# A change to a kernel

A Trainium2 kernel in raw Bass. Each change is traced through the code before it is run; then its result is given, and at the end why.

## The inputs

From the reference program:

~~~python
D_MODEL = 1024
BATCH = 1
SEQ = 256
DEPTH = 2
N_SELF = DEPTH // 2
N_CROSS = DEPTH - N_SELF
N_DENSE = (DEPTH + 1) // 2
N_MOE = DEPTH // 2
CONV_WIDTH = 3
N_HEADS = 16
HEAD_DIM = D_MODEL // N_HEADS
BLOCK_Q = 128
D_FF = 2816
D_FF_EXPERT = 2816
N_EXPERTS = 8
TOP_K = 2
RMS_EPS = 1e-6
kernel_name = "yoco_shortconv_stickbreaking_moe"
_drawn_inputs = setup_inputs
def setup_inputs(seed: int = 0) -> dict:
    key = jax.random.key(seed)
    ks = jax.random.split(key, 16)
    f32 = jnp.float32
    d = D_MODEL
    def nrm(k, shape, fan_in):
        return jax.random.normal(k, shape, f32) * (fan_in ** -0.5)
    def gain(k, shape):
        return 1.0 + 0.02 * jax.random.normal(k, shape, f32)
    return {
        "x": jax.random.normal(ks[0], (BATCH, SEQ, d), f32),
        "g_mix": gain(ks[1], (DEPTH, d)),
        "g_ffn": gain(ks[2], (DEPTH, d)),
        "g_final": gain(ks[3], (d,)),
        "a_w_in": nrm(ks[4], (N_SELF, d, 3 * d), d),
        "a_conv_w": nrm(ks[5], (N_SELF, CONV_WIDTH, d), CONV_WIDTH),
        "a_w_out": nrm(ks[6], (N_SELF, d, d), d),
        "g_kv": gain(ks[7], (d,)),
        "w_kv": nrm(ks[8], (d, 2 * d), d),
        "b_w_q": nrm(ks[9], (N_CROSS, d, d), d),
        "b_w_o": nrm(ks[10], (N_CROSS, d, d), d),
        "ffn_w_gu": nrm(ks[11], (N_DENSE, d, 2 * D_FF), d),
        "ffn_w_down": nrm(ks[12], (N_DENSE, D_FF, d), D_FF),
        "moe_w_router": nrm(ks[13], (N_MOE, d, N_EXPERTS), d),
        "moe_w_gu": nrm(ks[14], (N_MOE, N_EXPERTS, d, 2 * D_FF_EXPERT), d),
        "moe_w_down": nrm(ks[15], (N_MOE, N_EXPERTS, D_FF_EXPERT, d), D_FF_EXPERT),
    }
def setup_inputs(seed=0):
    import zlib
    import numpy as np
    out = dict(_drawn_inputs(seed))
    spreads = {}
    factors = {}
    for name, (base, spread) in spreads.items():
        noise = np.random.default_rng([zlib.crc32(name.encode()), seed]).standard_normal(out[name].shape)
        drawn = base * np.exp(spread * noise) if base else spread * noise
        out[name] = __import__('jax').numpy.asarray(drawn.astype(out[name].dtype))
    for name, factor in factors.items():
        out[name] = (out[name] * factor).astype(out[name].dtype)
    return out
~~~

## The kernel

This version passes the check below. Parts that the changes do not touch are left out, as marked.

~~~python
from contextlib import ExitStack
import concourse.bass as bass
from concourse import mybir
F32 = mybir.dt.float32
F32R = mybir.dt.float32r
I32 = mybir.dt.int32
ALU = mybir.AluOpType
ACT = mybir.ActivationFunctionType
AX = mybir.AxisListType
P = 128
SEQ = 256
D = 1024
KT = D // P
TT = SEQ // P
F = 2816
FC = 256
STEPS = F // FC
NH = 16
HD = D // NH
NE = 8
EPS = 1e-6
UNIT = 2048
HALF = UNIT // 2
RAW = 11
SPLIT = 6
CONV = 3
MAX_ITEMS = NE + 3
U_WIN = 0
# ... lines 29 to 32 left out
U_Q = U_K + 4
U_WO = U_Q + 4
U_MOE = U_WO + 4
ITEM_UNITS = 3 * STEPS
# ... lines 37 to 46 left out
def slot_of(u):
    return SLOTS_STATIC[u] if u < U_MOE else SLOTS_MOE[(u - U_MOE) % RAW]
# ... lines 49 to 53 left out
def lin(reg, by, const):
    return const + by * reg if isinstance(reg, int) else reg * by + const
ITEM_ORDER = [("gu", 0, 0), ("gu", 0, 1)]
for _j in range(1, STEPS):
    ITEM_ORDER += [("gu", _j, 0), ("gu", _j, 1), ("down", _j - 1, 0)]
ITEM_ORDER += [("down", STEPS - 1, 0)]
# ... lines 60 to 67 stand in the diff
        return j if j in (0, STEPS - 1) else None
    return j + 1 if kind == "down" and j < STEPS - 2 else None
def trunk(nc, x_in, g_mix, g_ffn, g_final, w_in, conv_w, w_out, g_kv, w_kv, w_q, w_o,
          ffn_gu, ffn_down, w_router, moe_gu, moe_down, out):
    with ExitStack() as ctx:
        def sb(name, shape, dt=F32):
            return ctx.enter_context(nc.sbuf_tensor(name, shape, dt))
        def sem(name):
            return ctx.enter_context(nc.semaphore(name))
        raw = sb("raw", [P, RAW * UNIT])
# ... lines 78 to 80 left out
        xq = sb("xq", [P, TT, D])
        hT_hi = sb("hT_hi", [P, TT, KT, P], F32R)
        hT_lo = sb("hT_lo", [P, TT, KT, P], F32R)
        mix_hi = sb("mix_hi", [P, UNIT], F32R)
        mix_lo = sb("mix_lo", [P, UNIT], F32R)
        hTf = sb("hTf", [P, 2, 512])
        act_sb = sb("act_sb", [P, 2, FC])
        actT_hi = sb("actT_hi", [P, 2, FC], F32R)
        actT_lo = sb("actT_lo", [P, 2, FC], F32R)
        ident = sb("ident", [P, P])
        neg_upto = sb("neg_upto", [P, P], F32R)
        neg_all = sb("neg_all", [P, P], F32R)
        before = sb("before", [P, P])
        ones = sb("ones", [P, P])
        iota = sb("iota", [P, P])
# ... lines 96 to 99 left out
        onehotT = sb("onehotT", [P, TT, P], F32R)
        vecT = sb("vecT", [P, 64])
        small = sb("small", [P, 640])
        taken = [0]
        def cut(n, *shape):
            at = taken[0]
            taken[0] += n
            v = small[:, at:at + n]
            if len(shape) == 2:
                v = v.rearrange("p (a b) -> p a b", a=shape[0])
            return v
        eps_col = cut(1)
        ssq, std, rstd = cut(10, 5, 2), cut(10, 5, 2), cut(10, 5, 2)
# ... lines 113 to 119 stand in the diff
        over, overpos = cut(8), cut(8)
        overhot = cut(24, 3, 8)
        item_pos, item_gate = cut(24, 2, 12), cut(24, 2, 12)
        pos_now, gate_now = cut(2), cut(2)
        table = cut(4)
        score, expo = cut(16, 2, 8), cut(16, 2, 8)
        scr8 = cut(24, 3, 8)
        iota_i = sb("iota_i", [P, P], I32)
        table_i = sb("table_i", [P, 4], I32)
        rw = sb("rw", [P, KT, NE])
        rw_hi = sb("rw_hi", [P, KT * NE + P], F32R)
        rw_lo = sb("rw_lo", [P, KT * NE + P], F32R)
# ... lines 132 to 135 left out
        conv_b = raw[:, 10 * UNIT + 512:10 * UNIT + 1024].rearrange("p (c n) -> p c n", c=2)
        vrows = raw[0:64, 8 * UNIT:8 * UNIT + P]
# ... lines 138 to 143 stand in the diff
        qT = xq[:, :, :].rearrange("p a b -> p (a b)").rearrange("p (c n) -> p c n", c=KT)
        hflat_hi = hT_hi[:, :, :, :].rearrange("p a b c -> p (a b c)")
# ... lines 146 to 152 left out
        y_hi, y_lo = hflat_hi[:, D:2 * D], hflat_lo[:, D:2 * D]
        mixT_hi = mix_hi[:, :].rearrange("p (c n) -> p c n", c=KT)
# ... lines 155 to 160 stand in the diff
        def gain_of(which, quarter_bank):
            at = GAIN[which] + 4 * quarter_bank
            return vecT[:, at:at + 4].unsqueeze(2).to_broadcast([P, 4, P])
# ... lines 164 to 171 stand in the diff
        diag_done = sem("diag_done")
        tr_done = sem("tr_done")
        hm_done, hh_done, ht_done = sem("hm_done"), sem("hh_done"), sem("ht_done")
        c_copied, conv_done, ch_done, cl_done = sem("c_copied"), sem("conv_done"), sem("ch_done"), sem("cl_done")
        silu_done, act_done = sem("silu_done"), sem("act_done")
        at_done, ah_done, al_done = sem("at_done"), sem("ah_done"), sem("al_done")
        kq_copied, v_copied = sem("kq_copied"), sem("v_copied")
        z_done, l_done, m_done = sem("z_done"), sem("l_done"), sem("m_done")
# ... lines 180 to 186 stand in the diff
        xg_ps, xg_done = sem("xg_ps"), sem("xg_done")
        oneh_done, onehT_ps, onehT_done = sem("oneh_done"), sem("onehT_ps"), sem("onehT_done")
        yh_done, yl_done, sc_done, comb_done = sem("yh_done"), sem("yl_done"), sem("sc_done"), sem("comb_done")
        out_done, tap_done = sem("out_done"), sem("tap_done")
# ... lines 191 to 202 left out
        def _(sp):
            def load(u, src, reg=0, units=0):
# ... lines 205 to 212 left out
                else:
                    n = src.shape[1]
                    dst = slot(s).rearrange("p (k n) -> p k n", k=n)
                    for g in range(2):
                        part = slice(g * n // 2, (g + 1) * n // 2)
# ... lines 218 to 230 stand in the diff
                for c in range(3):
# ... lines 232 to 237 stand in the diff
            load(U_FFN + 3, gu_src(ffn_gu[0], 1, 1))
            load(U_FFN + 4, rows_src(ffn_down[0], 0))
# ... lines 240 to 250 left out
            for k in range(4):
                load(U_WO + k, rows_src(w_o[0], k))
# ... lines 253 to 259 stand in the diff
            with sp.Fori(1, NE) as i:
                item(moe_gu[0][i], moe_down[0][i], i)
            sp.wait_ge(tbl_done, 1)
            items = sp.value_load(table_i[0:1, 0:1], min_val=NE, max_val=MAX_ITEMS)
# ... lines 264 to 268 left out
            sp.dma_start(xq[:, 0, :], g_final.rearrange("(a n) -> a n", a=1).to_broadcast([P, D])).then_inc(gf_in, 16)
            for t in range(TT):
                sp.wait_ge(out_done, t + 1)
                sp.dma_start(out[0, t * P:(t + 1) * P, :], x[:, t]).then_inc(out_s, 16)
            sp.wait_ge(out_s, 16 * TT)
# ... lines 274 to 302 stand in the diff
            pool.drain()
# ... lines 304 to 313 stand in the diff
                    act.activation(whi[:, ring(at)], slot(s)[:, h * HALF:(h + 1) * HALF],
                                   ACT.Copy).then_inc(hi_done, 1)
            def square(n, t, scratch):
                act.activation(scratch, x[:, t], ACT.Square, accum_out=ssq[:, n, t:t + 1])
                act.drain()
            def deviation(n):
                act.activation(std[:, n], ssq[:, n], ACT.Sqrt, bias=eps_col, scale=1.0 / D).then_inc(std_done, 1)
            def h_quarter(n, q, reg=0, to=hT_hi):
                act.wait_ge(hm_done, lin(reg, 2, n + 1))
                act.activation(to[:, q // 2, 4 * (q % 2):4 * (q % 2) + 4, :],
                               hTf[:, n % 2, :].rearrange("p (k n) -> p k n", k=4), ACT.Copy).then_inc(hh_done, 1)
            def silu(gate_up_unit, bank, buf, scale, reg=0, units=0):
                act.wait_ge(half_used, lin(reg, 2 * units, 2 * gate_up_unit + 2))
                act.activation(act_sb[:, buf, :], ps[:, bank, 0:FC], ACT.Silu, scale=scale).then_inc(silu_done, 1)
            def act_high(n, bank, buf, reg=0, tiles=0):
                act.wait_ge(at_done, lin(reg, tiles, n + 1))
                act.activation(actT_hi[:, buf, :], ps[:, bank, 0:FC], ACT.Copy).then_inc(ah_done, 1)
            def conv_high(m, reg=0):
# ... lines 332 to 343 stand in the diff
            split(U_WIN + 1)
            split(U_WIN + 2)
# ... lines 346 to 361 left out
            act.wait_ge(x_ready, 4)
            square(1, 1, xq[:, 1])
# ... lines 364 to 369 stand in the diff
                split(U_FFN + 3, r, 3, 1)
                for b in range(TT):
# ... lines 372 to 424 left out
            def out_high(k):
                act.wait_ge(o_copied, 2 * k + 2)
                act.activation(mixT_hi[:, 2 * k:2 * k + 2, :], oT[:, 2 * k:2 * k + 2, :], ACT.Copy).then_inc(oh_done, 1)
            for r in range(KT + 1):
# ... lines 429 to 431 left out
                    attention_weights(r - 1)
                if 1 <= r <= 3:
# ... lines 434 to 441 stand in the diff
            square(3, 0, xq[:, 0])
            for q in range(2):
                h_quarter(16 + q, q)
            act.wait_ge(x_ready, 12)
            square(3, 1, xq[:, 1])
            for q in range(2, 4):
# ... lines 448 to 454 stand in the diff
            for t in range(TT):
                act.activation(expo[:, t], logits[:, t], ACT.Exp, bias=nmax[:, t:t + 1]).then_inc(expo_done, 1)
# ... lines 457 to 472 stand in the diff
            items = act.value_load(table_i[0:1, 0:1], min_val=NE, max_val=MAX_ITEMS)
            with act.Fori(0, items) as i:
                for n in range(3, ITEM_UNITS + 3):
                    kind, j, part = ITEM_ORDER[n - 3]
                    if kind == "gu" and part == 1:
                        silu(U_MOE + n - 3, 4 + j % 2, j % 2, rstd_slot, i, ITEM_UNITS)
                    if kind == "gu" and part == 1 and j == 1:
                        act.wait_ge(onehT_ps, i + 1)
                        act.activation(onehotT[:, :, :].rearrange("p a b -> p (a b)"), ps[:, 3, 0:2 * P],
                                       ACT.Copy).then_inc(onehT_done, 1)
# ... lines 483 to 510 stand in the diff
                                      ALU.subtract).then_inc(lo_done, 1)
            def inverse(n):
                dve.wait_ge(std_done, n + 1)
                dve.reciprocal(rstd[:, n], std[:, n]).then_inc(rstd_done, 1)
# ... lines 515 to 523 left out
            def scale_quarter(n, bank, gain, q, reg=0, tr=0):
                dve.wait_ge(tr_done, lin(reg, 2, tr + 1))
                if n >= 2:
                    dve.wait_ge(ht_done, lin(reg, 2, n - 1))
                dve.tensor_tensor(hTf[:, n % 2, :].rearrange("p (k n) -> p k n", k=4),
                                  ps[:, bank, :].rearrange("p (k n) -> p k n", k=4), gain_of(gain, q % 2),
                                  ALU.mult).then_inc(hm_done, 1)
            def low_quarter(n, q, reg=0, to=(hT_hi, hT_lo)):
                dve.wait_ge(hh_done, lin(reg, 2, n + 1))
                k = 4 * (q % 2)
                dve.tensor_tensor(to[1][:, q // 2, k:k + 4, :], hTf[:, n % 2, :].rearrange("p (k n) -> p k n", k=4),
                                  to[0][:, q // 2, k:k + 4, :], ALU.subtract).then_inc(ht_done, 1)
            def quarter_pair(n, tr, q0, gain, to=(hT_hi, hT_lo)):
                for q in (q0, q0 + 1):
                    scale_quarter(n + q, q, gain, q, tr=tr + q)
                for q in (q0, q0 + 1):
                    low_quarter(n + q, q, to=to)
# ... lines 541 to 581 left out
            def gate_b(m, reg=0):
                dve.wait_ge(half_used, lin(reg, 6, 6 * m + 6))
                dve.tensor_tensor(conv_a, conv_a, ps[:, 6, :].rearrange("p (c n) -> p c n", c=2),
                                  ALU.mult).then_inc(conv_done, 1)
            def conv_low(m, reg=0):
                dve.wait_ge(ch_done, lin(reg, 1, m + 1))
# ... lines 588 to 601 stand in the diff
            rows(1)
# ... lines 603 to 611 stand in the diff
                split(U_WIN + 4, r, 3)
                gate_b(0, r)
                split(U_WIN + 5, r, 3)
                conv_low(0, r)
                dve.drain()
# ... lines 617 to 625 left out
            quarter_pair(4, 4, 0, "ffn0")
            split(U_FFN + 1)
# ... lines 628 to 633 stand in the diff
                for b in range(TT):
                    mult(b, 4 + b, b, rstd[:, 1, b:b + 1], r, TT)
# ... lines 636 to 688 left out
            def out_low(k):
                dve.wait_ge(oh_done, k + 1)
                dve.tensor_tensor(mixT_lo[:, 2 * k:2 * k + 2, :], oT[:, 2 * k:2 * k + 2, :],
                                  mixT_hi[:, 2 * k:2 * k + 2, :], ALU.subtract).then_inc(ol_done, 1)
            for r in range(KT + 2):
# ... lines 694 to 700 left out
                if 1 <= r <= 3:
                    split(U_WO + r - 1)
# ... lines 703 to 719 stand in the diff
            for t in range(TT):
                dve.tensor_scalar(logits[:, t], ps[:, 7, NE * t:NE * (t + 1)], rstd[:, 3, t:t + 1], None, ALU.mult)
            dve.drain()
# ... lines 723 to 730 left out
            dve.drain()
            dve.tensor_reduce(rank, pair_gt, AX.X, ALU.add)
            dve.drain()
            dve.tensor_scalar(sel, rank, 1.5, None, ALU.is_lt).then_inc(sel_done, 1)
# ... lines 735 to 746 stand in the diff
                dve.drain()
                for t in range(TT):
# ... lines 749 to 762 stand in the diff
            dve.tensor_scalar(over, ps[:, 7, 2 * NE:3 * NE], P + 0.5, None, ALU.is_gt)
            dve.drain()
# ... lines 765 to 784 left out
            dve.drain()
# ... lines 786 to 796 stand in the diff
            last.then_inc(yl_done, 1)
            split(U_MOE + 2)
            dve.wait_ge(tbl_done, 1)
            items = dve.value_load(table_i[0:1, 0:1], min_val=NE, max_val=MAX_ITEMS)
            with dve.Fori(0, items) as i:
                for n in range(3, ITEM_UNITS + 3):
                    kind, j, part = ITEM_ORDER[n - 3]
                    if kind == "gu" and part == 1:
                        mult(ACT_FFN + j, 4 + j % 2, j % 2, rstd_slot, i, STEPS)
# ... lines 806 to 831 stand in the diff
        def _(pe):
# ... lines 833 to 836 left out
            def half(at, reg=0, units=0):
                pe.wait_ge(lo_done, lin(reg, 2 * units, at + 1))
# ... lines 839 to 849 stand in the diff
                            last = product(ps[:, bank, c * SEQ:(c + 1) * SEQ].rearrange("p (t n) -> p t n", t=TT),
                                           weights(r0 + 256 * k + P * c, P),
# ... lines 852 to 859 stand in the diff
                                            ends[0] and h == 0, ends[1] and h == 1)
                    last.then_inc(half_used, 1)
# ... lines 862 to 865 left out
            def k_rows_last(units, left, before_last):
                halves = [(2 * u + h, kt0 + h, first and h == 0) for u, kt0, first in units for h in range(2)]
                for t in range(TT):
                    for n, (at, kt, first) in enumerate(halves):
                        end = n == len(halves) - 1
                        if end and t == 1:
                            before_last()
                        last = rows_product(half(at), left(kt, t), (2 * t, 2 * t + 1), first, end)
                        if t == 1:
                            last.then_inc(half_used, 1)
                        elif end:
                            last.then_inc(y0_done, 1)
            def gate_up(ua, tokens, banks, reg=0, units=0):
                for part in range(2):
                    for h in range(2):
                        r0 = half(2 * (ua + part) + h, reg, units)
                        for t in range(tokens):
                            for k in range(2):
                                kt = 4 * part + 2 * h + k
                                last = product(ps[:, banks[t], :], (hT_hi[:, t, kt, :], hT_lo[:, t, kt, :]),
                                               weights(r0 + 512 * k, 512), first=(kt == 0), last=(kt == KT - 1))
                        last.then_inc(half_used, 1)
            def mix_left(kt, t):
# ... lines 889 to 902 stand in the diff
                    last = pe.matmul(ps[:, 3, t * P:(t + 1) * P], ones[:, :], onehot[:, t, :], start=True, stop=True)
                last.then_inc(rrow_ps, 1)
            def act_transposes(n, bank, buf, reg=0, tiles=0):
                pe.wait_ge(act_done, lin(reg, tiles, n + 1))
# ... lines 907 to 923 stand in the diff
                to_cols(U_WIN + 1, 5, r, 3)
# ... lines 925 to 1022 left out
            def weighted_values(c):
                pe.wait_ge(p_done, c + 1)
                for h in range(2):
                    rows = slice(HD * h, HD * (h + 1))
                    cols = slice((2 * c + h) * HD, (2 * c + h + 1) * HD)
                    pe.matmul(ps[rows, Z_BANK[c], 0:SEQ], vtok[:, 0, cols], wpart[c % 2][:, h, 0:SEQ], start=True,
                              stop=False, skip_group_check=True)
# ... lines 1030 to 1038 stand in the diff
            scores(1)
            queries(2)
            for r in range(1, KT + 2):
# ... lines 1042 to 1046 left out
                    scores(r + 1)
                if r == 2:
# ... lines 1049 to 1059 stand in the diff
                if kt % 4 == 0:
                    pe.wait_ge(ht_done, 16 + 3 + kt // 4)
# ... lines 1062 to 1086 left out
            def gather_transposes(item):
                for q in range(2):
                    pe.wait_ge(xg_done, item * 2 + (q + 1))
                    for k in range(4):
                        last = pe.transpose(ps[:, 2 + q, k * P:(k + 1) * P], hTf[:, q, k * P:(k + 1) * P], ident[:, :])
                    last.then_inc(tr_done, 1)
            def expert_down(j, i):
                pe.wait_ge(al_done, i * STEPS + (ACT_FFN + j + 1))
                k_rows(U_MOE + ITEM_ORDER.index(("down", j, 0)), 0,
# ... lines 1096 to 1108 stand in the diff
            gather_transposes(0)
            pe.wait_ge(tbl_done, 1)
            items = pe.value_load(table_i[0:1, 0:1], min_val=NE, max_val=MAX_ITEMS)
            with pe.Fori(0, items) as i:
                pe.wait_ge(ht_done, i * 2 + (HT_NORMS + 2))
# ... lines 1114 to 1135 stand in the diff
                    if j < STEPS - 1:
                        act_transposes(ACT_FFN + j, 6 + j % 2, j % 2, i, STEPS)
# ... lines 1138 to 1155 left out
~~~

## The check

Each version is built for the chip and then run in the instruction-level simulator with its race detector on. The run must end, and the outputs must be finite and agree with the reference within bounds. A version can fail by a data race, a semaphore race, a deadlock, NaN or inf, wrong values, a read of memory that it has not written, or a refusal by the build. The simulator fills memory that was never written with NaN and refuses most reads of bytes that still belong to an earlier tile.

## Change 1, to the kernel above

~~~diff
--- before.py
+++ after.py
@@ -60,8 +60,9 @@
 ACT_FFN = TT * STEPS
 TR_NORMS = 4 * 4
 HT_NORMS = 5 * 4
+FIRST_QUARTERS = (0, 2, 1, 3)
 Z_BANK = [4, 6, 2, 4, 6, 2, 4, 6]
-SCATTER_BANK = (2, 3, 0, 1)
+SCATTER_BANK = (2, 0)
 def tile_after(n):
     kind, j, part = ITEM_ORDER[n]
     if kind == "gu" and part == 1:
@@ -113,7 +114,6 @@
         rstd_slot = cut(1)
         logits, ismax, nmax = cut(16, 2, 8), cut(2), cut(2)
         rank, sel, gate, den, rden = cut(16, 2, 8), cut(16, 2, 8), cut(16, 2, 8), cut(2), cut(2)
-        posm = cut(16, 2, 8)
         tap_now = cut(6, 3, 2)
         pair_gt, pair_eq = (cut(128).rearrange("p (t a b) -> p t a b", t=TT, a=NE) for _ in range(2))
         lower8 = cut(64, 8, 8)
@@ -138,6 +138,7 @@
         ATT = 7 * UNIT
         lpart = [raw[:, ATT + 768 * b:ATT + 768 * (1 + b)].rearrange("p (h n) -> p h n", h=2) for b in range(2)]
         wpart = [raw[:, ATT + 768 * (2 + b):ATT + 768 * (3 + b)].rearrange("p (h n) -> p h n", h=2) for b in range(2)]
+        g_row = raw[:, 5 * UNIT:5 * UNIT + D]
         oT = raw[:, 6 * UNIT:7 * UNIT].rearrange("p (c n) -> p c n", c=KT)
         kT = raw[:, 9 * UNIT:10 * UNIT].rearrange("p (c n) -> p c n", c=KT)
         vtok = raw[:, 10 * UNIT:11 * UNIT].rearrange("p (s n) -> p s n", s=TT)
@@ -155,6 +156,8 @@
         mixT_lo = mix_lo[:, :].rearrange("p (c n) -> p c n", c=KT)
         xs_hi = mix_hi[:, :].rearrange("p (a n) -> p a n", a=TT)
         xs_lo = mix_lo[:, :].rearrange("p (a n) -> p a n", a=TT)
+        def two(row):
+            return row.rearrange("p (a n) -> p a n", a=2)
         ps = ctx.enter_context(nc.psum_tensor("ps", [P, 8, 512], F32))
         GAIN = {"mix0": 0, "mix1": 8, "ffn0": 16, "ffn1": 24, "kv": 32}
         TAP = 40
@@ -164,8 +167,9 @@
         raw_in = [sem(f"raw_in{s}") for s in range(RAW)]
         hi_done, lo_done = sem("hi_done"), sem("lo_done")
         half_used = sem("half_used")
-        x_in_s, vec_in, rw_in, gf_in, out_s = sem("x_in"), sem("vec_in"), sem("rw_in"), sem("gf_in"), sem("out_s")
-        const_done = sem("const_done")
+        x_in_s, vec_in, rw_in, gr_in, gf_in, out_s = (
+            sem("x_in"), sem("vec_in"), sem("rw_in"), sem("gr_in"), sem("gf_in"), sem("out_s"))
+        ident_done, const_done = sem("ident_done"), sem("const_done")
         vecT_ps, vecT_done = sem("vecT_ps"), sem("vecT_done")
         y0_done, x_ready = sem("y0_done"), sem("x_ready")
         std_done, rstd_done, rrow_ps, rrow_done = sem("std_done"), sem("rstd_done"), sem("rrow_ps"), sem("rrow_done")
@@ -180,7 +184,7 @@
         lh_done, ll_done, s_done = sem("lh_done"), sem("ll_done"), sem("s_done")
         p_done, o_done, o_copied = sem("p_done"), sem("o_done"), sem("o_copied")
         oh_done, ol_done = sem("oh_done"), sem("ol_done")
-        xs_hi_done, xs_done, rh_done, rl_done = sem("xs_hi_done"), sem("xs_done"), sem("rh_done"), sem("rl_done")
+        gx_done, xs_hi_done, xs_done, rh_done, rl_done = sem("gx_done"), sem("xs_hi_done"), sem("xs_done"), sem("rh_done"), sem("rl_done")
         lT_ps, lT_done, rslot_ps, rslot_done = sem("lT_ps"), sem("lT_done"), sem("rslot_ps"), sem("rslot_done")
         logits_ps, nmax_done, expo_done, sel_done, pos_ps, tbl_done = (
             sem("logits_ps"), sem("nmax_done"), sem("expo_done"), sem("sel_done"), sem("pos_ps"), sem("tbl_done"))
@@ -218,13 +222,6 @@
                         sp.dma_start(dst[:, part, :], src[:, part, :]).then_inc(raw_in[s], 16)
             for t in range(TT):
                 sp.dma_start(x[:, t], x_in[0, t * P:(t + 1) * P, :]).then_inc(x_in_s, 16)
-            row = 0
-            for src in (g_mix.rearrange("a (k p) -> (a k) p", p=P), g_ffn.rearrange("a (k p) -> (a k) p", p=P),
-                        g_kv.rearrange("(k p) -> k p", p=P), conv_w[0].rearrange("a (k p) -> (a k) p", p=P)):
-                n = src.shape[0]
-                sp.dma_start(raw[row:row + n, 8 * UNIT:8 * UNIT + P], src).then_inc(vec_in, 16)
-                row += n
-            sp.dma_start(rw[:, :, :], w_router[0].rearrange("(k p) e -> p k e", p=P)).then_inc(rw_in, 16)
             for c in range(3):
                 load(U_WIN + c, cols_src(w_in[0], c * D))
             with sp.Fori(0, 3) as r:
@@ -232,6 +229,7 @@
                     load(U_WIN + 3 + c, cols_src(w_in[0], r * 256 + (c * D + 256)), r, 3)
             for k in range(4):
                 load(U_WOUT + k, rows_src(w_out[0], k))
+            sp.dma_start(rw[:, :, :], w_router[0].rearrange("(k p) e -> p k e", p=P)).then_inc(rw_in, 16)
             load(U_FFN, gu_src(ffn_gu[0], 0, 0))
             load(U_FFN + 1, gu_src(ffn_gu[0], 0, 1))
             load(U_FFN + 2, gu_src(ffn_gu[0], 1, 0))
@@ -253,7 +251,11 @@
             def item(gu_w, down_w, i, order=ITEM_ORDER, first=False):
                 for n, (kind, j, part) in enumerate(order):
                     if first and n < RAW and slot_of(U_MOE + n) == 6:
+                        sp.wait_ge(lo_done, 2 * (U_WO + 3) + 2)
+                        sp.dma_start(g_row, g_ffn[1:2, :].to_broadcast([P, D])).then_inc(gr_in, 16)
                         sp.wait_ge(ol_done, 4)
+                    if first and slot_of(U_MOE + n) == 5 and n < RAW:
+                        sp.wait_ge(gx_done, TT)
                     load(U_MOE + n, gu_src(gu_w, j, part) if kind == "gu" else rows_src(down_w, j),
                          0 if first else i, 0 if first else ITEM_UNITS)
             item(moe_gu[0, 0], moe_down[0, 0], 0, first=True)
@@ -274,29 +276,30 @@
         @block.gpsimd
         def _(pool):
             pool.memset(ident[:, :], 0.0)
+            pool.drain()
+            pool.affine_select(out=ident[:, :], in_=ident[:, :], compare_op=ALU.not_equal, fill=1.0,
+                               base=0, pattern=[[-1, P]], channel_multiplier=1).then_inc(ident_done, 1)
             pool.memset(ones[:, :], 1.0)
             pool.memset(eps_col, EPS)
             pool.memset(conv_u[:, :, 0:2], 0.0)
             pool.memset(rw_hi[:, :].bitcast(F32), 0.0)
             pool.memset(rw_lo[:, :].bitcast(F32), 0.0)
             pool.memset(lower8, 1.0)
-            pool.memset(hTf[:, 0, 0:P], -1.0)
-            pool.memset(item_pos, -1.0)
+            pool.memset(act_sb[:, 0, 0:P], -1.0)
+            pool.memset(item_pos, 0.0)
             pool.memset(item_gate, 0.0)
-            pool.iota(iota_i[:, :], pattern=[[1, P]], base=0, channel_multiplier=0)
+            pool.iota(iota_i[:, :], pattern=[[1, P]], base=1, channel_multiplier=0)
             pool.drain()
-            pool.affine_select(out=ident[:, :], in_=ident[:, :], compare_op=ALU.not_equal, fill=1.0,
-                               base=0, pattern=[[-1, P]], channel_multiplier=1)
             pool.affine_select(out=before[:, :], in_=ones[:, :], compare_op=ALU.is_gt, fill=0.0,
                                base=0, pattern=[[1, P]], channel_multiplier=-1)
             pool.affine_select(out=lower8, in_=lower8, compare_op=ALU.is_gt, fill=0.0,
                                base=0, pattern=[[1, 8], [-1, 8]], channel_multiplier=0)
-            pool.affine_select(out=hTf[:, 0, P:2 * P], in_=hTf[:, 0, 0:P], compare_op=ALU.is_ge, fill=0.0,
+            pool.affine_select(out=act_sb[:, 0, P:2 * P], in_=act_sb[:, 0, 0:P], compare_op=ALU.is_ge, fill=0.0,
                                base=0, pattern=[[-1, P]], channel_multiplier=1)
             pool.tensor_copy(iota[:, :], iota_i[:, :])
             pool.drain()
-            pool.tensor_copy(neg_all[:, :], hTf[:, 0, 0:P])
-            pool.tensor_copy(neg_upto[:, :], hTf[:, 0, P:2 * P])
+            pool.tensor_copy(neg_all[:, :], act_sb[:, 0, 0:P])
+            pool.tensor_copy(neg_upto[:, :], act_sb[:, 0, P:2 * P])
             pool.tensor_copy(ident_r, ident[:, :])
             for t in range(2):
                 pool.tensor_scalar(drop[:, t], before[:, :], -1.0, 1e30, ALU.add, ALU.mult)
@@ -304,10 +307,10 @@
             pool.memset(scr8[:, 0, 0:1], 0.0).then_inc(const_done, 1)
         @block.scalar
         def _(act):
-            def split(u, reg=0, units=0, loads=0):
+            def split(u, reg=0, units=0, loads=0, halves=(0, 1)):
                 s = slot_of(u)
                 act.wait_ge(raw_in[s], lin(reg, 32 * loads, landed(u)))
-                for h in range(2):
+                for h in halves:
                     at = 2 * u + h
                     if at >= SPLIT:
                         act.wait_ge(half_used, lin(reg, 2 * units, at - SPLIT + 1))
@@ -332,12 +335,18 @@
                 act.wait_ge(conv_done, lin(reg, 1, m + 1))
                 act.activation(mix_hi[:, bass.ds(lin(reg, 512, 512 * m), 512)], conv_a.rearrange("p c n -> p (c n)"),
                                ACT.Copy).then_inc(ch_done, 1)
+            row = 0
+            for src in (g_mix.rearrange("a (k p) -> (a k) p", p=P), g_ffn.rearrange("a (k p) -> (a k) p", p=P),
+                        g_kv.rearrange("(k p) -> k p", p=P), conv_w[0].rearrange("a (k p) -> (a k) p", p=P)):
+                n = src.shape[0]
+                act.dma_start(raw[row:row + n, 8 * UNIT:8 * UNIT + P], src).then_inc(vec_in, 16)
+                row += n
+            for h in range(2):
+                for n in (2 * h, 2 * h + 1):
+                    h_quarter(n, FIRST_QUARTERS[n])
+                split(U_WIN, halves=(h,))
             act.wait_ge(const_done, 1)
-            act.wait_ge(rw_in, 16)
-            act.activation(rw_hi[:, 0:KT * NE], rw[:, :, :].rearrange("p k e -> p (k e)"), ACT.Copy).then_inc(rh_done, 1)
-            split(U_WIN)
-            for q in range(4):
-                h_quarter(q, q)
+            act.wait_ge(x_in_s, 16 * TT)
             for t in range(TT):
                 square(0, t, xq[:, t])
             deviation(0)
@@ -364,6 +373,8 @@
             for q in range(2, 4):
                 h_quarter(4 + q, q)
             deviation(1)
+            act.wait_ge(rw_in, 16)
+            act.activation(rw_hi[:, 0:KT * NE], rw[:, :, :].rearrange("p k e -> p (k e)"), ACT.Copy).then_inc(rh_done, 1)
             act.wait_ge(rstd_done, 2)
             def ffn_step(r, tile_unit):
                 split(U_FFN + 2, r, 3, 1)
@@ -434,8 +445,8 @@
                     split(U_WO + r - 1)
                 if r in (4, 6, 8):
                     out_high(r // 2 - 2)
+            out_high(3)
             split(U_WO + 3)
-            out_high(3)
             split(U_MOE)
             split(U_MOE + 1)
             act.wait_ge(x_ready, 10)
@@ -448,7 +459,8 @@
                 h_quarter(16 + q, q)
             deviation(3)
             for t in range(TT):
-                act.activation(xs_hi[:, t], x[:, t], ACT.Copy).then_inc(xs_hi_done, 1)
+                act.wait_ge(gx_done, t + 1)
+                act.activation(xs_hi[:, t], xq[:, t], ACT.Copy).then_inc(xs_hi_done, 1)
             act.preload_act_table(ACT.Exp)
             split(U_MOE + 2)
             act.wait_ge(nmax_done, 1)
@@ -457,16 +469,20 @@
             def slot_rstd():
                 act.activation(rstd_slot, ps[:, 5, 0:1], ACT.Copy).then_inc(rslot_done, 1)
             def gathered(item):
-                act.wait_ge(ht_done, lin(item, 2, HT_NORMS))
                 for q in range(2):
                     act.wait_ge(xg_ps, lin(item, 2, q + 1))
                     act.activation(hTf[:, q, :], ps[:, 2 + q, :], ACT.Copy).then_inc(xg_done, 1)
+            def item_high(item):
+                for q in range(2):
+                    act.wait_ge(tr_done, lin(item, 2, TR_NORMS + q + 1))
+                    act.activation(hT_hi[:, 0, 4 * q:4 * q + 4, :], ps[:, 2 + q, :].rearrange("p (k n) -> p k n", k=4),
+                                   ACT.Copy).then_inc(hh_done, 1)
+            act.wait_ge(ht_done, HT_NORMS)
             gathered(0)
+            act.preload_act_table(ACT.Silu)
+            item_high(0)
             act.wait_ge(rslot_ps, 1)
             slot_rstd()
-            act.preload_act_table(ACT.Silu)
-            for q in range(2):
-                h_quarter(HT_NORMS + q, q)
             act.activation(onehotT[:, 0, :], ident[:, :], ACT.Copy, scale=0.0)
             act.activation(onehotT[:, 1, :], ident[:, :], ACT.Copy, scale=0.0).then_inc(onehT_done, 1)
             act.wait_ge(tbl_done, 1)
@@ -483,28 +499,29 @@
                     if kind == "down" and j == STEPS - 3:
                         gathered(i + 1)
                     if kind == "gu" and part == 1 and j == STEPS - 1:
+                        item_high(i + 1)
+                    done = tile_after(n - 3)
+                    if done is not None:
+                        act_high(ACT_FFN + done, 6 + done % 2, done % 2, i, STEPS)
+                    if kind == "gu" and part == 1 and j == STEPS - 1:
                         act.wait_ge(rslot_ps, i + 2)
                         act.wait_ge(act_done, i * STEPS + (ACT_FFN + STEPS))
                         slot_rstd()
-                        for q in range(2):
-                            h_quarter(HT_NORMS + 2 + q, q, i)
-                    done = tile_after(n - 3)
-                    if done is not None:
-                        act_high(ACT_FFN + done, 6 + done % 2, done % 2, i, STEPS)
+                    if n == ITEM_UNITS + 2:
+                        act.wait_ge(half_used, i * (2 * ITEM_UNITS) + 2 * (U_MOE + ITEM_UNITS))
+                        act.activation(two(y_hi), ps[:, 0:2, :], ACT.Copy).then_inc(yh_done, 1)
                     split(U_MOE + n, i, ITEM_UNITS, 3)
-                for c in range(2):
-                    act.wait_ge(half_used, i * (2 * ITEM_UNITS) + 2 * (U_MOE + ITEM_UNITS))
-                    act.activation(y_hi[:, 512 * c:512 * (c + 1)], ps[:, c, :], ACT.Copy).then_inc(yh_done, 1)
-            act.wait_ge(comb_done, items * 4 + 4)
-            hflat = hTf[:, :, :].rearrange("p a b -> p (a b)")
-            for t in range(TT):
-                square(4, t, hflat)
-            deviation(4)
+            act.preload_act_table(ACT.Sqrt)
+            for t in range(TT):
+                act.wait_ge(comb_done, items * TT + (t + 1))
+                square(4, t, hTf[:, :, :].rearrange("p a b -> p (a b)"))
+                act.activation(std[:, 4, t:t + 1], ssq[:, 4, t:t + 1], ACT.Sqrt, bias=eps_col,
+                               scale=1.0 / D).then_inc(std_done, 1)
         @block.vector
         def _(dve):
-            def split(u, reg=0, units=0):
+            def split(u, reg=0, units=0, halves=(0, 1)):
                 s = slot_of(u)
-                for h in range(2):
+                for h in halves:
                     at = 2 * u + h
                     dve.wait_ge(hi_done, lin(reg, 2 * units, at + 1))
                     dve.tensor_tensor(wlo[:, ring(at)], slot(s)[:, h * HALF:(h + 1) * HALF], whi[:, ring(at)],
@@ -588,14 +605,17 @@
                 at = bass.ds(lin(reg, 512, 512 * m), 512)
                 dve.tensor_tensor(mix_lo[:, at], conv_a.rearrange("p c n -> p (c n)"), mix_hi[:, at],
                                   ALU.subtract).then_inc(cl_done, 1)
-            dve.wait_ge(const_done, 1)
-            dve.wait_ge(x_in_s, 16 * TT)
             dve.wait_ge(vecT_ps, 1)
             dve.tensor_copy(vecT[:, :], ps[:, 7, 0:64]).then_inc(vecT_done, 1)
             dve.wait_ge(vecT_done, 1)
-            quarter_pair(0, 0, 0, "mix0")
-            quarter_pair(0, 0, 2, "mix0")
-            split(U_WIN)
+            for h in range(2):
+                for n in (2 * h, 2 * h + 1):
+                    q = FIRST_QUARTERS[n]
+                    scale_quarter(n, q, "mix0", q, tr=n)
+                for n in (2 * h, 2 * h + 1):
+                    low_quarter(n, FIRST_QUARTERS[n])
+                split(U_WIN, halves=(h,))
+            dve.wait_ge(const_done, 1)
             inverse(0)
             diagonals(0)
             split(U_WIN + 1)
@@ -603,9 +623,6 @@
             dve.tensor_tensor(rrow2[:, :], rrow[:, :], rrow[:, :], ALU.mult)
             dve.drain()
             split(U_WIN + 2)
-            dve.wait_ge(rh_done, 1)
-            dve.tensor_tensor(rw_lo[:, 0:KT * NE], rw[:, :, :].rearrange("p k e -> p (k e)"), rw_hi[:, 0:KT * NE],
-                              ALU.subtract).then_inc(rl_done, 1)
             with dve.Fori(0, 3) as r:
                 split(U_WIN + 3, r, 3)
                 conv(0, r)
@@ -628,6 +645,9 @@
             add_result(U_FFN - 1, 0, 1)
             quarter_pair(4, 4, 2, "ffn0")
             inverse(1)
+            dve.wait_ge(rh_done, 1)
+            dve.tensor_tensor(rw_lo[:, 0:KT * NE], rw[:, :, :].rearrange("p k e -> p (k e)"), rw_hi[:, 0:KT * NE],
+                              ALU.subtract).then_inc(rl_done, 1)
             def ffn_step(r):
                 split(U_FFN + 2, r, 3)
                 split(U_FFN + 3, r, 3)
@@ -703,17 +723,19 @@
                 if r in (5, 7):
                     out_low((r - 5) // 2)
             out_low(2)
+            out_low(3)
             split(U_WO + 3)
-            out_low(3)
             split(U_MOE)
             add_result(U_MOE - 1, 2, 0)
             quarter_pair(16, 12, 0, "ffn1")
             add_result(U_MOE - 1, 2, 1)
             quarter_pair(16, 12, 2, "ffn1")
             inverse(3)
-            for t in range(TT):
-                dve.wait_ge(xs_hi_done, t + 1)
-                dve.tensor_tensor(xs_lo[:, t], x[:, t], xs_hi[:, t], ALU.subtract).then_inc(xs_done, 1)
+            dve.wait_ge(gr_in, 16)
+            for t in range(TT):
+                dve.tensor_tensor(xq[:, t], x[:, t], g_row, ALU.mult).then_inc(gx_done, 1)
+            dve.wait_ge(xs_hi_done, 1)
+            dve.tensor_tensor(xs_lo[:, 0], xq[:, 0], xs_hi[:, 0], ALU.subtract).then_inc(xs_done, 1)
             dve.wait_ge(lT_ps, 1)
             dve.tensor_copy(logitsT, ps[0:NE, 6, 0:SEQ]).then_inc(lT_done, 1)
             dve.wait_ge(logits_ps, 1)
@@ -735,12 +757,12 @@
             dve.tensor_reduce(ismax, logits, AX.X, ALU.max)
             dve.drain()
             dve.tensor_scalar(nmax, ismax, -1.0, None, ALU.mult).then_inc(nmax_done, 1)
+            dve.wait_ge(xs_hi_done, 2)
+            dve.tensor_tensor(xs_lo[:, 1], xq[:, 1], xs_hi[:, 1], ALU.subtract).then_inc(xs_done, 1)
             dve.wait_ge(sel_done, 1)
             dve.wait_ge(pos_ps, 1)
             place = ps[:, 7, 0:2 * NE].rearrange("p (t e) -> p t e", t=TT)
-            dve.scalar_tensor_tensor(posm, place, 1.0, sel, ALU.add, ALU.mult)
-            dve.drain()
-            dve.tensor_scalar(item_pos[:, :, 0:NE], posm, -1.0, None, ALU.add)
+            dve.scalar_tensor_tensor(item_pos[:, :, 0:NE], place, 1.0, sel, ALU.add, ALU.mult)
             dve.drain()
             def one_hots(item):
                 dve.tensor_copy(pos_now, item_pos[:, :, bass.ds(item, 1)].rearrange("p t o -> p (t o)"))
@@ -749,14 +771,18 @@
                     dve.tensor_scalar(onehot[:, t], iota[:, :], pos_now[:, t:t + 1], None, ALU.is_equal)
                 dve.drain()
                 dve.tensor_copy(onehot_r[:, :, :], onehot[:, :, :]).then_inc(oneh_done, 1)
+            def item_low(item):
+                for q in range(2):
+                    dve.wait_ge(hh_done, lin(item, 2, HT_NORMS + q + 1))
+                    dve.tensor_tensor(hT_lo[:, 0, 4 * q:4 * q + 4, :], ps[:, 2 + q, :].rearrange("p (k n) -> p k n", k=4),
+                                      hT_hi[:, 0, 4 * q:4 * q + 4, :], ALU.subtract).then_inc(ht_done, 1)
             def combine(r):
                 dve.tensor_copy(gate_now, item_gate[:, :, bass.ds(r, 1)].rearrange("p t o -> p (t o)"))
                 dve.drain()
-                for q in range(4):
-                    dve.wait_ge(sc_done, r * 4 + (q + 1))
-                    xs = x[:, q // 2, 512 * (q % 2):512 * (q % 2) + 512]
-                    dve.scalar_tensor_tensor(xs, ps[:, SCATTER_BANK[q], :], gate_now[:, q // 2:q // 2 + 1], xs,
-                                             ALU.mult, ALU.add).then_inc(comb_done, 1)
+                for t in range(TT):
+                    dve.wait_ge(sc_done, r * TT + (t + 1))
+                    dve.scalar_tensor_tensor(two(x[:, t]), ps[:, SCATTER_BANK[t]:SCATTER_BANK[t] + 2, :],
+                                             gate_now[:, t:t + 1], two(x[:, t]), ALU.mult, ALU.add).then_inc(comb_done, 1)
             one_hots(0)
             dve.wait_ge(expo_done, TT)
             dve.tensor_tensor(score, expo, sel, ALU.mult)
@@ -786,11 +812,10 @@
             dve.tensor_reduce(table[:, 1:4], scr8, AX.X, ALU.add)
             dve.tensor_scalar(table[:, 0:1], table[:, 0:1], float(NE), None, ALU.add)
             dve.drain()
+            dve.tensor_scalar(table[:, 1:4], table[:, 1:4], -1.0, 0.0, ALU.add, ALU.max)
+            dve.drain()
             dve.tensor_copy(table_i[:, :], table).then_inc(tbl_done, 1)
-            for q in range(2):
-                scale_quarter(HT_NORMS + q, 2 + q, "ffn1", q, tr=TR_NORMS + q)
-            for q in range(2):
-                low_quarter(HT_NORMS + q, q)
+            item_low(0)
             for y in (y_hi, y_lo):
                 last = dve.tensor_scalar(y.rearrange("p (a n) -> p a n", n=P),
                                          ones[:, :].unsqueeze(1).to_broadcast([P, KT, P]), 0.0, None, ALU.mult)
@@ -806,26 +831,23 @@
                     if kind == "gu" and part == 1 and j == 0:
                         combine(i)
                     if kind == "gu" and part == 1 and j == STEPS - 1:
-                        for q in range(2):
-                            scale_quarter(HT_NORMS + 2 + q, 2 + q, "ffn1", q, i, tr=TR_NORMS + 2 + q)
-                        for q in range(2):
-                            low_quarter(HT_NORMS + 2 + q, q, i)
+                        item_low(i + 1)
                     done = tile_after(n - 3)
                     if done is not None:
                         act_low(ACT_FFN + done, 6 + done % 2, done % 2, i, STEPS)
                     if n == ITEM_UNITS - 5:
                         dve.wait_ge(onehT_ps, i + 1)
                         one_hots(i + 1)
+                    if n == ITEM_UNITS + 2:
+                        dve.wait_ge(yh_done, i + 1)
+                        dve.tensor_tensor(two(y_lo), ps[:, 0:2, :], two(y_hi), ALU.subtract).then_inc(yl_done, 1)
                     split(U_MOE + n, i, ITEM_UNITS)
-                for c in range(2):
-                    dve.wait_ge(yh_done, i * 2 + (c + 1))
-                    dve.tensor_tensor(y_lo[:, 512 * c:512 * (c + 1)], ps[:, c, :], y_hi[:, 512 * c:512 * (c + 1)],
-                                      ALU.subtract).then_inc(yl_done, 1)
             combine(items)
-            inverse(4)
             dve.wait_ge(gf_in, 16)
-            dve.wait_ge(rstd_done, 5)
-            for t in range(TT):
+            for t in range(TT):
+                dve.wait_ge(std_done, 4 + t + 1)
+                dve.reciprocal(rstd[:, 4, t:t + 1], std[:, 4, t:t + 1]).then_inc(rstd_done, 1)
+                dve.wait_ge(rstd_done, 4 + t + 1)
                 dve.scalar_tensor_tensor(x[:, t], x[:, t], rstd[:, 4, t:t + 1], xq[:, 0], ALU.mult,
                                          ALU.mult).then_inc(out_done, 1)
         @block.tensor
@@ -839,11 +861,11 @@
                 return ring(at).start
             def weights(start, n):
                 return whi[:, start:start + n], wlo[:, start:start + n]
-            def to_cols(u, bank, reg=0, units=0, hs=(hT_hi, hT_lo), fresh=None):
+            def to_cols(u, bank, reg=0, units=0, hs=(hT_hi, hT_lo), fresh=False):
                 for h in range(2):
                     r0 = half(2 * u + h, reg, units)
-                    if fresh is not None:
-                        pe.wait_ge(ht_done, fresh + 3 + h)
+                    if fresh:
+                        pe.wait_ge(ht_done, 2 + 2 * h)
                     for c in range(2):
                         for k in range(4):
                             kt = 4 * h + k
@@ -852,8 +874,8 @@
                                            (hs[0][:, :, kt, :], hs[1][:, :, kt, :]),
                                            first=(h == 0 and c == 0 and k == 0), last=(kt == KT - 1))
                     last.then_inc(half_used, 1)
-            def k_rows(u, kt0, left, tokens, banks, ends, reg=0, units=0):
-                for h in range(2):
+            def k_rows(u, kt0, left, tokens, banks, ends, reg=0, units=0, halves=(0, 1)):
+                for h in halves:
                     r0 = half(2 * u + h, reg, units)
                     for t in range(tokens):
                         last = rows_product(r0, left(kt0 + h, t), banks[2 * t:2 * t + 2],
@@ -889,14 +911,15 @@
                 return mixT_hi[:, kt, t * P:(t + 1) * P], mixT_lo[:, kt, t * P:(t + 1) * P]
             def h_left(kt, t):
                 return hT_hi[:, t, kt, :], hT_lo[:, t, kt, :]
+            def transpose_quarter(q):
+                for k in range(4):
+                    kt = 4 * (q % 2) + k
+                    last = pe.transpose(ps[:, q, k * P:(k + 1) * P], x[:, q // 2, kt * P:(kt + 1) * P], ident[:, :])
+                last.then_inc(tr_done, 1)
             def transposes(n, t):
                 for q in (2 * t, 2 * t + 1):
-                    if n:
-                        pe.wait_ge(x_ready, 4 * (n - 1) + q + 1)
-                    for k in range(4):
-                        kt = 4 * (q % 2) + k
-                        last = pe.transpose(ps[:, q, k * P:(k + 1) * P], x[:, t, kt * P:(kt + 1) * P], ident[:, :])
-                    last.then_inc(tr_done, 1)
+                    pe.wait_ge(x_ready, 4 * (n - 1) + q + 1)
+                    transpose_quarter(q)
             def spread_rstd(n):
                 pe.wait_ge(diag_done, 2 * n)
                 for t in range(TT):
@@ -907,17 +930,18 @@
                 for s in range(2):
                     last = pe.transpose(ps[:, bank, s * P:(s + 1) * P], act_sb[:, buf, s * P:(s + 1) * P], ident[:, :])
                 last.then_inc(at_done, 1)
-            pe.wait_ge(const_done, 1)
+            pe.wait_ge(ident_done, 1)
             pe.wait_ge(vec_in, 64)
             pe.transpose(ps[:, 7, 0:64], vrows, ident[0:64, 0:64]).then_inc(vecT_ps, 1)
             pe.wait_ge(x_in_s, 16 * TT)
-            transposes(0, 0)
-            transposes(0, 1)
+            for q in FIRST_QUARTERS:
+                transpose_quarter(q)
             def win_step(r, first):
                 if not first:
                     pe.wait_ge(c_copied, r)
-                to_cols(U_WIN, 4, r, 3, fresh=0 if first else None)
+                to_cols(U_WIN, 4, r, 3, fresh=first)
                 if first:
+                    pe.wait_ge(const_done, 1)
                     spread_rstd(1)
                 else:
                     pe.wait_ge(conv_done, r)
@@ -1030,9 +1054,12 @@
                     last = pe.matmul(ps[rows, Z_BANK[c], P:SEQ], vtok[:, 1, cols], wpart[c % 2][:, h, SEQ:384],
                                      start=False, stop=True, skip_group_check=True)
                 last.then_inc(o_done, 1)
-            def out_rows(k):
+            def out_rows(k, halves):
                 pe.wait_ge(ol_done, k + 1)
-                k_rows(U_WO + k, 2 * k, mix_left, TT, range(4), (k == 0, False))
+                k_rows(U_WO + k, 2 * k, mix_left, TT, range(4), (k == 0, False), halves=halves)
+            def late_left(kt, t):
+                pe.wait_ge(ol_done, kt // 2 + 1)
+                return mix_left(kt, t)
             queries(0)
             queries(1)
             scores(0)
@@ -1049,11 +1076,10 @@
                     queries(3)
                 if r == 7:
                     pe.wait_ge(o_copied, 6)
-                    out_rows(0)
-                if r == 8:
-                    out_rows(1)
-            pe.wait_ge(ol_done, 4)
-            k_rows_last([(U_WO + 2, 4, False), (U_WO + 3, 6, False)], mix_left, lambda: transposes(3, 0))
+                    out_rows(0, (0, 1))
+                if r >= 8:
+                    out_rows(1, (r - 8,))
+            k_rows_last([(U_WO + 2, 4, False), (U_WO + 3, 6, False)], late_left, lambda: transposes(3, 0))
             transposes(3, 1)
             pe.wait_ge(rl_done, 1)
             for kt in range(KT):
@@ -1096,13 +1122,14 @@
                        lambda h, t: (actT_hi[:, j % 2, P * h:P * (h + 1)], actT_lo[:, j % 2, P * h:P * (h + 1)]),
                        1, (0, 1), (j == 0, j == STEPS - 1), i, ITEM_UNITS)
             def scatter(r):
-                pe.wait_ge(yl_done, r * 2 + 1)
+                pe.wait_ge(yl_done, r + 1)
                 pe.wait_ge(onehT_done, r + 1)
-                for q in range(4):
-                    cols = slice(512 * (q % 2), 512 * (q % 2) + 512)
-                    pe.matmul(ps[:, SCATTER_BANK[q], :], onehotT[:, q // 2, :], y_hi[:, cols], start=True, stop=False)
-                    pe.matmul(ps[:, SCATTER_BANK[q], :], onehotT[:, q // 2, :], y_lo[:, cols], start=False,
-                              stop=True).then_inc(sc_done, 1)
+                for t in range(TT):
+                    for c in range(2):
+                        bank, cols = SCATTER_BANK[t] + c, slice(512 * c, 512 * c + 512)
+                        pe.matmul(ps[:, bank, :], onehotT[:, t, :], y_hi[:, cols], start=True, stop=False)
+                        last = pe.matmul(ps[:, bank, :], onehotT[:, t, :], y_lo[:, cols], start=False, stop=True)
+                    last.then_inc(sc_done, 1)
             pe.wait_ge(xs_done, TT)
             gather(0)
             gather_rstd()
@@ -1114,22 +1141,23 @@
                 for j in range(STEPS):
                     n = 0 if j == 0 else 3 * j - 1
                     pe.wait_ge(act_done, i * STEPS + (ACT_FFN + max(j - 1, 0)))
+                    if j == STEPS - 1:
+                        gather_transposes(i + 1)
                     gate_up(U_MOE + n, 1, (4 + j % 2,), i, ITEM_UNITS)
                     if j == 0:
                         scatter(i)
                     if j == 1:
-                        pe.wait_ge(comb_done, i * 4 + 2)
+                        pe.wait_ge(comb_done, i * TT + 1)
                         for t in range(TT):
                             last = pe.transpose(ps[:, 3, t * P:(t + 1) * P], onehot[:, t, :], ident[:, :])
                         last.then_inc(onehT_ps, 1)
-                        pe.wait_ge(comb_done, i * 4 + 4)
+                        pe.wait_ge(comb_done, i * TT + 2)
                     if j == STEPS - 2:
                         pe.wait_ge(onehT_done, i + 2)
                         gather(i + 1)
                     if j == STEPS - 1:
                         pe.wait_ge(act_done, i * STEPS + (ACT_FFN + j))
                         gather_rstd()
-                        gather_transposes(i + 1)
                         act_transposes(ACT_FFN + j, 6 + j % 2, j % 2, i, STEPS)
                     if j > 0:
                         expert_down(j - 1, i)
~~~

### Trace

1. Hunks in diff order:
- Constants: `FIRST_QUARTERS`, `SCATTER_BANK = (2, 0)`.
- Names: `posm` dropped; `g_row` over raw slot 5, `two()`, `gr_in`, `ident_done`, `gx_done` added.
- SP: vector DMAs leave, `rw` is later, `g_row` DMA and a `gx_done` wait join the first item.
- Pool: ident first, scratch in `act_sb`, `iota` base 1, `item_pos` zero.
- ACT: vector DMAs, halved U_WIN split, later `rw_hi`, xs from `xq`, `item_high`, one y copy over banks 0-1, per-tile final deviation.
- DVE: the matching halves, `gx_done`, `item_low`, two-bank `combine`, table minus 1, per-tile finish.
- PE: `fresh` flag, quarter order, split `out_rows(1)`, `late_left`, scatter in two increments, `gather_transposes` before the last `gate_up`.

2. Start. Pool does memset, drain, affine_select on ident, then `ident_done`; PE waits on it and on `vec_in` 64, which is four DMAs of 16. Their rows are 16+16+8+24 = 64, so `vrows` is filled. `ones`, `eps_col` and the conv borders are still guarded by `const_done`: ACT before squares, DVE before `inverse(0)`, PE before `spread_rstd(1)`. `hTf` is used by DVE before `const_done`, but Pool's scratch is now `act_sb[:, 0, 0:256]`, first needed much later. The wait that guards slot 8's first load is SP's `ol_done` 4 in the first item.

3. Quarter order. PE transposes q = 0,2,1,3, making `tr_done` 1..4. DVE `scale_quarter(n, q, ..., tr=n)` waits n+1 and reads bank q: n=1 reads bank 2, n=3 bank 3. `low_quarter` n=0,1 makes `ht_done` 2, covering kt 0-3 of both tiles, exactly what `to_cols` h=0 reads after `2 + 2*h`. h=1 waits 4. For n=2, `ht_done` >= 1 frees hTf[0]. ACT takes n in the same order. The removed DVE wait on `x_in_s` is carried by PE's wait and `tr_done`.

4. Router weights. Is the later `rw` DMA in a cycle? SP issues it after U_WOUT's loads; ACT waits `rw_in` after `deviation(1)`, DVE waits `rh_done` after `inverse(1)`, and ACT's next wait is `rstd_done` 2, already supplied. No cycle; the router waits `rl_done`.

5. `g_row`. SP waits `lo_done` through U_WO+3, so both engines have finished reading every static unit up to there. The split of U_WO+3 needs `half_used` 2·U_WO+2, supplied by `out_rows(0)`. DVE waits `gr_in`, writes `xq[:, t]`, and slot 5's load waits `gx_done` 2. This needs slot 6 to precede slot 5 in `SLOTS_MOE`, and slot 5 not to hold U_MOE or U_MOE+1; the list is left out, and this remains the one open spot here. Attention holds slots 6-10, which suits a layout with slot 5 late.

6. `xq` content. ACT squared into `xq` before `std_done` 4; DVE passes `inverse(3)` first, so the writes are ordered. ACT reads after `gx_done` t+1, DVE subtracts after `xs_hi_done`. The ffn1 gain applied here replaces the one formerly in item `scale_quarter`, so the product is the same. SP's `g_final` DMA to `xq[:, 0]` follows `tbl_done`, later than both readers.

7. WO tail. `k_rows` takes halves (0,) at r=8 and (1,) at r=9; the loop runs to KT+1 = 9. Both have ends[0] False. `late_left` kt 4,5 wait `ol_done` 3, kt 6,7 wait 4. ACT `out_high(3)` precedes `split(U_WO+3)`, and DVE `out_low(3)` likewise; split U_MOE needs `half_used` 2·U_WO+4, met by r=9. U_MOE+1 half 0 needs 2·U_WO+5, from the t=1 pass, before the last product's `x_ready` wait. It runs on.

8. Positions. `item_pos` is (place+1)·sel: 0 for unselected, 1.. otherwise; `iota` now starts at 1, so the same slots match and 0 matches none. Expert ids summed against `iota` would come out one high, and `-1.0`, `max 0.0` restores them, a drain on both sides. Lines 765-784 and any other use of `iota` or `posm` are left out.

9. Item transposes, item i, j=10. PE needs `xg_done` 2(i+1)+q+1 before its last gate_up. ACT gives it at n=31 (down 8). Does ACT get there? Its split at n=30 needs gu(9,1) used, done in j=9 before `gather(i+1)`. Yes. Banks 2, 3: each transpose follows that bank's ACT copy.

10. The suspicious overlap: `item_high(i+1)` overwrites `hT_hi[:, 0]`, which gate_up(10) reads, and `tr_done` now fires before gate_up. At n=33 ACT first runs `silu(U_MOE+30)`, waiting `half_used` 2·(U_MOE+30)+2, that is, all of gate_up(10). DVE's `item_low` waits `hh_done` after that. The silu wait closes it. `hh_done` had 20 from norms, so 21, 22 for item 0 agree; `ht_done` likewise reaches 22, the next item's 24.

11. hTf in `gathered(i+1)`: its previous reader is PE's transposes of item i, and ACT waited on their `tr_done` in `item_high(i)`. The removed `ht_done` wait is needed only once and is kept before `gathered(0)`.

12. ACT order at n=33 is item_high, act_high(10), then `slot_rstd` after `act_done` i·11+33. PE runs gather_rstd before act_transposes(10); DVE does mult(10), item_low, act_low(10). No circular wait. `rstd_slot` is overwritten only after its last mult.

13. y. At n=35 ACT waits for unit 32 (down 10). Splits 33, 34 need at most units 30, 31, so PE can reach it. ACT reads banks 0-1 into `two(y_hi)`, `yh_done` i+1; DVE then writes y_lo, `yl_done` reaching i+2. Scatter r waits r+1: initial zeros give 1. The Trainium skill's advanced details page allows one instruction to read several PSUM banks; DVE's other operand is in SBUF, so there is only one PSUM tensor input.

14. Scatter. t=0 uses banks 2,3, t=1 banks 0,1. `sc_done` 2r+t+1 fires on the last matmul of the pair, and by the Trainium skill's tensor engine page matmuls complete in order. PE rewrites bank 3 after `comb_done` 2i+1 and banks 0,1 after 2i+2. Banks 2,3 were last read by item_low; for the scatters inside the loop, the `ht_done` wait covers that.

15. End. `combine(items)` gives `comb_done` items·2+1, +2. ACT squares, drains, takes the root: `std_done` 5, 6. DVE waits each, waits its own `rstd_done` 5, 6, then rewrites x[:, t] after ACT's read of that tile. Output DMAs follow.

16. Weighing: printed counts, banks and readers agree. The riskiest new access is ACT's early write to `hT_hi[:, 0]`, closed by silu's `half_used` wait. The residue lies in unseen lines: slot order, uses of `posm`/`iota`. The forecast is that the version passes.

Verdict before the run: it passes the check (chance of passing: 86 in 100).

### Result

The version failed with a data race.

~~~text
RaceCondition: Single-core race (core 0)
READ(small) without proper synchronization with prior op WRITE(small) which is Activation instruction #270, but this READ is only synchronized with Activation instructions through #269.
Prior Instruction I-1760 : ACT Activation wait:S[rslot_ps]>=1 out=[dt.float32@small_set+31:[[640, 128], [1, 1]]] in=[dt.float32@ps_set+2560:[[4096, 128], [1, 1]], 0, 1, 0] func=ActivationFunctionType.Copy  update:S[rslot_done]++1
Current Instruction I-1796 : ACT Activation wait:S[half_used]>=R[Activation_tmp_1793] out=[dt.float32@act_sb_set:[[512, 128], [1, 256]]] in=[dt.float32@ps_set+2048:[[4096, 128], [1, 256]], 0, dt.float32@small_set+31:[[640, 128], [1, 1]], 0] func=ActivationFunctionType.Silu  update:S[silu_done]++1
~~~

## Trying a fix

The write is ACT's first `slot_rstd()`, instruction #270, `rslot_ps` >= 1, which copies bank 5 into `rstd_slot` (`small` column 31). The reader is the Silu inside the item loop that writes `act_sb` from bank 4 with that column as `scale`. Its `half_used` wait orders it only through #269. Formerly the two `h_quarter` calls followed `slot_rstd()`: their `hh_done` led through DVE's `ht_done` to PE's first `gate_up` and back by `half_used`. The change puts `item_high(0)` before `slot_rstd()`, so that chain proves only the earlier copies. `onehT_done` comes later but PE waits on it only in `scatter(0)`, after that `gate_up`. The first read needs completion of the copy: ACT can wait on its own `rslot_done`, keeping the new order. Later items are covered: `split(U_MOE + n, ...)` at n = 33 follows `slot_rstd()`, and the next `gate_up` waits on its `lo_done`.

~~~diff
--- before.py
+++ after.py
@@ -486,4 +486,5 @@
             act.activation(onehotT[:, 0, :], ident[:, :], ACT.Copy, scale=0.0)
             act.activation(onehotT[:, 1, :], ident[:, :], ACT.Copy, scale=0.0).then_inc(onehT_done, 1)
+            act.wait_ge(rslot_done, 1)
             act.wait_ge(tbl_done, 1)
             items = act.value_load(table_i[0:1, 0:1], min_val=NE, max_val=MAX_ITEMS)
~~~

`slot_rstd()` raises `rslot_done` to 1 on completion, and the new wait stands after it and before the loop, so every first-item Silu follows the write. The increment is already issued, so no circular wait arises, and no count changes; the later increments are ordered after this wait on ACT. The main risk is a fault the race hid, chiefly in the left-out overflow lines that may still use zero-based positions or `iota`. Chance of passing: 83 in 100.

The patched version passed the check.

The run confirms the cause: waiting on `rslot_done` lets the version pass, and the wait cures the race, though the patched version was not run on a chip. "PE waits on it only in `scatter(0)`" is too narrow: `pe.wait_ge(onehT_done, i + 2)` stands in the loop as well, also after that `gate_up`. ACT gives up going on to `value_load` before the copy completes. Moving `slot_rstd()` back before `item_high(0)` would undo part of the change.

## Why change 1 failed

The deciding rule comes from the message: issue order on ACT does not order this read, so a wait at or before the reader must reach an increment raised by the write or by a later compute instruction of ACT, or a drain must stand between them, as `act.drain()` does in `square`. The old position of `slot_rstd()` gave that by accident. The Trainium skill's Vector engine page measured a stale ScalarE `scale` operand for consecutive ops; here two `onehotT` copies and two split copies intervene, so harm on a chip is unclear.

The trace in hindsight. Step 12 fell short. It closed the buffer with "`rstd_slot` is overwritten only after its last mult", which tests only the overwrite against the old reader. The new read after the new write was never traced. The step took up the late `slot_rstd` only inside the loop, where the later split covers it, and no step traced the same move before the loop, where the race lies. Step 16 then named `hT_hi[:, 0]` as the riskiest access. Its claims that the printed readers agree and that the residue lies in unseen lines were false, since the fault stands in printed lines.

The printed code was enough: no printed ACT line waits on `rslot_done`, and what it took was walking back ACT's waits between the copy and the first Silu, `tbl_done` and the `half_used` wait among them. Steps 9, 10 and 13 hold. The worry of step 8 about unseen uses of `iota` and positions did not come true in the patched version's run.

To carry over. When a change reorders instructions on one engine, take each result that the same engine later reads, a scale or bias operand included, and look for a drain between the two or walk the waits before the read back to an increment raised by the write or by a later compute instruction of that engine, separately for the first loop trip. Incidental cover by a later instruction's semaphore is lost when that instruction moves ahead of the write, unless another increment or a drain orders the read.
